# Start-up order of the sync load queue and of GpSimd's pad zeroing and first weight splits

A Trainium2 kernel in raw Bass, reviewed for correctness before it was run.

## The reference

~~~python
import jax, jax.numpy as jnp
from jax import lax
import numpy as np
import math
D_MODEL = 1024
BATCH = 1
SEQ = 1024
DEPTH = 1
N_ATTN_HEADS = 8
HEAD_DIM = 64
ATTN_WIDTH = N_ATTN_HEADS * HEAD_DIM
CONV_GROUPS = 8
CONV_WIDTH = 512
CONV_K = 3
D_FF = 4 * D_MODEL
PLE_DIM = 256
Q_BLOCK = 128
EPS = 1e-6
SPLIT_SIZES = (ATTN_WIDTH, ATTN_WIDTH, ATTN_WIDTH, CONV_WIDTH, CONV_WIDTH, CONV_WIDTH, D_MODEL, D_MODEL)
SPLIT_POINTS = tuple(int(v) for v in np.cumsum(SPLIT_SIZES)[:-1])
D_IN = sum(SPLIT_SIZES)
def rms_norm(x, g):
    xf = x.astype(jnp.float32)
    var = jnp.mean(xf * xf, axis=-1, keepdims=True)
    return (xf * lax.rsqrt(var + EPS) * g.astype(jnp.float32)).astype(x.dtype)
def stick_breaking_attention(q, k, v):
    b, h, s, dh = q.shape
    nblk = s // Q_BLOCK
    scale = dh ** -0.5
    kf = k.astype(jnp.float32)
    vf = v.astype(jnp.float32)
    q_blocks = q.reshape(b, h, nblk, Q_BLOCK, dh).transpose(2, 0, 1, 3, 4)
    key_pos = jnp.arange(s, dtype=jnp.int32)
    starts = jnp.arange(nblk, dtype=jnp.int32) * Q_BLOCK
    def block(args):
        qb, start = args
        z = jnp.einsum('bhqd,bhkd->bhqk', qb.astype(jnp.float32), kf) * scale
        q_pos = start + jnp.arange(Q_BLOCK, dtype=jnp.int32)
        causal = key_pos[None, :] < q_pos[:, None]
        log_beta = jax.nn.log_sigmoid(z)
        log_keep = jnp.where(causal, log_beta - z, 0.0)
        between = lax.cumsum(log_keep, axis=3, reverse=True) - log_keep
        w = jnp.where(causal, jnp.exp(log_beta + between), 0.0)
        return jnp.einsum('bhqk,bhkd->bhqd', w, vf)
    out = lax.map(block, (q_blocks, starts))
    return out.transpose(1, 2, 0, 3, 4).reshape(b, h, s, dh).astype(q.dtype)
def causal_depthwise_conv(u, w):
    c = u.shape[-1]
    return lax.conv_general_dilated(
        u, w[:, None, :].astype(u.dtype), window_strides=(1,),
        padding=((CONV_K - 1, 0),), dimension_numbers=('NWC', 'WIO', 'NWC'),
        feature_group_count=c)
def first_inputs(seed: int = 0) -> dict:
    key = jax.random.key(seed)
    ks = jax.random.split(key, 20)
    f32 = jnp.float32
    def nrm(k, shape, fan_in):
        return jax.random.normal(k, shape, f32) * (fan_in ** -0.5)
    def gain(k, shape):
        return jnp.ones(shape, f32) + 0.05 * jax.random.normal(k, shape, f32)
    return {
        'x': jax.random.normal(ks[0], (BATCH, SEQ, D_MODEL), f32),
        'p': jax.random.normal(ks[1], (DEPTH, BATCH, SEQ, PLE_DIM), f32),
        'g_pre_mix': gain(ks[2], (DEPTH, D_MODEL)),
        'w_in': nrm(ks[3], (DEPTH, D_MODEL, D_IN), D_MODEL),
        'b_gate': 0.1 * jax.random.normal(ks[4], (DEPTH, 2 * D_MODEL), f32),
        'w_conv': nrm(ks[5], (DEPTH, CONV_K, CONV_WIDTH), CONV_K),
        'w_attn_out': nrm(ks[6], (DEPTH, ATTN_WIDTH, D_MODEL), ATTN_WIDTH),
        'w_conv_out': nrm(ks[7], (DEPTH, CONV_WIDTH, D_MODEL), CONV_WIDTH),
        'w_o': nrm(ks[8], (DEPTH, D_MODEL, D_MODEL), D_MODEL),
        'g_post_mix': gain(ks[9], (DEPTH, D_MODEL)),
        'g_pre_mlp': gain(ks[10], (DEPTH, D_MODEL)),
        'w_up': nrm(ks[11], (DEPTH, D_MODEL, D_FF), D_MODEL),
        'w_down': nrm(ks[12], (DEPTH, D_FF, D_MODEL), D_FF),
        'g_post_mlp': gain(ks[13], (DEPTH, D_MODEL)),
        'g_ple': gain(ks[14], (DEPTH, D_MODEL)),
        'w_ple_gate': nrm(ks[15], (DEPTH, D_MODEL, D_MODEL), D_MODEL),
        'w_ple_proj': nrm(ks[16], (DEPTH, PLE_DIM, D_MODEL), PLE_DIM),
    }
def first_block(x, p, g_pre_mix, w_in, b_gate, w_conv, w_attn_out, w_conv_out, w_o,
              g_post_mix, g_pre_mlp, w_up, w_down, g_post_mlp, g_ple, w_ple_gate, w_ple_proj):
    bsz, seq, _ = x.shape
    for i in range(DEPTH):
        h = rms_norm(x, g_pre_mix[i])
        proj = h @ w_in[i]
        q, k, v, cb, cc, cu, ga, gc = jnp.split(proj, SPLIT_POINTS, axis=-1)
        def heads(t):
            return t.reshape(bsz, seq, N_ATTN_HEADS, HEAD_DIM).transpose(0, 2, 1, 3)
        o = stick_breaking_attention(heads(q), heads(k), heads(v))
        o = o.transpose(0, 2, 1, 3).reshape(bsz, seq, ATTN_WIDTH)
        y_attn = o @ w_attn_out[i]
        y_conv = (cb * causal_depthwise_conv(cc * cu, w_conv[i])) @ w_conv_out[i]
        gates = jax.nn.sigmoid(jnp.concatenate([ga, gc], axis=-1) + b_gate[i])
        gate_attn, gate_conv = jnp.split(gates, 2, axis=-1)
        mixed = (gate_attn * y_attn + gate_conv * y_conv) @ w_o[i]
        x = x + rms_norm(mixed, g_post_mix[i])
        h = rms_norm(x, g_pre_mlp[i])
        f = jnp.square(jax.nn.relu(h @ w_up[i])) @ w_down[i]
        x = x + rms_norm(f, g_post_mlp[i])
        ple_gate = jax.nn.sigmoid(rms_norm(x, g_ple[i]) @ w_ple_gate[i])
        x = x + ple_gate * (p[i] @ w_ple_proj[i])
    return x
DEPTH_2 = 2
N_MEM = 256
BLOCK_Q = 128
MIX_WIDTH = D_MODEL
MEM_WIDTH = D_MODEL // 4
MAIN_WIDTH = MIX_WIDTH - MEM_WIDTH
MEM_HEADS = 4
MEM_DIM = MEM_WIDTH // MEM_HEADS
MLA_V = 64
MLA_HEADS = MAIN_WIDTH // MLA_V
MLA_NOPE = 64
MLA_ROPE = 32
MLA_QK = MLA_NOPE + MLA_ROPE
Q_LORA = 384
KV_LORA = 256
ROPE_THETA = 10000.0
MAX_POS_OFFSET = 4096
FOX_DIM = 64
FOX_HEADS = MAIN_WIDTH // FOX_DIM
N_A = (DEPTH_2 + 1) // 2
N_B = DEPTH_2 // 2
A_IN = Q_LORA + KV_LORA + MLA_ROPE + MEM_WIDTH + MIX_WIDTH
B_IN = 3 * MAIN_WIDTH + FOX_HEADS + MEM_WIDTH + MIX_WIDTH
def rms_norm_2(x, g):
    xf = x.astype(jnp.float32)
    y = xf * lax.rsqrt(jnp.mean(xf * xf, axis=-1, keepdims=True) + EPS)
    return (y * g.astype(jnp.float32)).astype(x.dtype)
def split_cols(a, sizes):
    idx = np.cumsum(sizes)[:-1].tolist()
    return jnp.split(a, idx, axis=-1)
def rope(x, pos):
    half = x.shape[-1] // 2
    inv = ROPE_THETA ** (-jnp.arange(half, dtype=jnp.float32) / half)
    ang = pos.astype(jnp.float32)[..., None] * inv
    if x.ndim == 4:
        ang = ang[:, :, None, :]
    cos, sin = jnp.cos(ang), jnp.sin(ang)
    x1 = x[..., :half].astype(jnp.float32)
    x2 = x[..., half:].astype(jnp.float32)
    return jnp.concatenate([x1 * cos - x2 * sin, x2 * cos + x1 * sin], axis=-1).astype(x.dtype)
def causal_block_attention(q, k, v, scale, log_f_cum=None):
    B, S, H, Dk = q.shape
    nb = S // BLOCK_Q
    qb = q.reshape(B, nb, BLOCK_Q, H, Dk).swapaxes(0, 1)
    blk = jnp.arange(nb)
    key_pos = jnp.arange(S)
    if log_f_cum is not None:
        f_t = log_f_cum.transpose(0, 2, 1)
        fb = jnp.moveaxis(f_t.reshape(B, H, nb, BLOCK_Q), 2, 0)
        xs = (blk, qb, fb)
    else:
        xs = (blk, qb)
    def one_block(args):
        i, q_i = args[0], args[1]
        s = jnp.einsum('bqhd,bkhd->bhqk', q_i, k,
                       preferred_element_type=jnp.float32) * scale
        if log_f_cum is not None:
            s = s + (args[2][..., None].astype(jnp.float32) - f_t[:, :, None, :].astype(jnp.float32))
        q_pos = i * BLOCK_Q + jnp.arange(BLOCK_Q)
        mask = key_pos[None, :] <= q_pos[:, None]
        s = jnp.where(mask, s, -jnp.inf)
        p = jax.nn.softmax(s, axis=-1)
        return jnp.einsum('bhqk,bkhd->bqhd', p.astype(v.dtype), v)
    out = lax.map(one_block, xs)
    return out.swapaxes(0, 1).reshape(B, S, H, v.shape[-1])
def memory_attention(q, k, v):
    s = jnp.einsum('bshd,bmhd->bhsm', q, k,
                   preferred_element_type=jnp.float32) * (MEM_DIM ** -0.5)
    p = jax.nn.softmax(s, axis=-1)
    return jnp.einsum('bhsm,bmhd->bshd', p.astype(v.dtype), v)
def mla_mixer(c_q, c_kv, k_r, pos, q_norm, kv_norm, w_q_up, w_kv_up):
    B, S, _ = c_q.shape
    q = (rms_norm_2(c_q, q_norm) @ w_q_up).reshape(B, S, MLA_HEADS, MLA_QK)
    q_nope, q_rope = q[..., :MLA_NOPE], rope(q[..., MLA_NOPE:], pos)
    kv = (rms_norm_2(c_kv, kv_norm) @ w_kv_up).reshape(B, S, MLA_HEADS, MLA_NOPE + MLA_V)
    k_nope, v = kv[..., :MLA_NOPE], kv[..., MLA_NOPE:]
    k_rope = jnp.broadcast_to(rope(k_r, pos)[:, :, None, :], (B, S, MLA_HEADS, MLA_ROPE))
    qf = jnp.concatenate([q_nope, q_rope], axis=-1)
    kf = jnp.concatenate([k_nope, k_rope], axis=-1)
    out = causal_block_attention(qf, kf, v, MLA_QK ** -0.5)
    return out.reshape(B, S, MAIN_WIDTH)
def fox_mixer(q, k, v, f_logit, b_f):
    B, S, _ = q.shape
    log_f = jax.nn.log_sigmoid(f_logit.astype(jnp.float32) + b_f.astype(jnp.float32))
    log_f_cum = jnp.cumsum(log_f, axis=1)
    qh = q.reshape(B, S, FOX_HEADS, FOX_DIM)
    kh = k.reshape(B, S, FOX_HEADS, FOX_DIM)
    vh = v.reshape(B, S, FOX_HEADS, FOX_DIM)
    out = causal_block_attention(qh, kh, vh, FOX_DIM ** -0.5, log_f_cum)
    return out.reshape(B, S, MAIN_WIDTH)
def second_inputs(seed: int = 0) -> dict:
    key = jax.random.key(seed)
    ks = jax.random.split(key, 16)
    f32 = jnp.float32
    def nrm(k, shape, fan_in):
        return jax.random.normal(k, shape, f32) * (fan_in ** -0.5)
    def gain(k, shape):
        return 1.0 + 0.01 * jax.random.normal(k, shape, f32)
    x = jax.random.normal(ks[0], (BATCH, SEQ, D_MODEL), f32)
    mem = jax.random.normal(ks[1], (BATCH, N_MEM, D_MODEL), f32)
    positions = (jax.random.randint(ks[2], (BATCH, 1), 0, MAX_POS_OFFSET, dtype=jnp.int32)
                 + jnp.arange(SEQ, dtype=jnp.int32)[None, :])
    return {
        "x": x,
        "mem": mem,
        "positions": positions,
        "norm_pre": gain(ks[3], (DEPTH_2, D_MODEL)),
        "norm_post": gain(ks[4], (DEPTH_2, D_MODEL)),
        "mem_norm": gain(ks[5], (D_MODEL,)),
        "w_mem_kv": nrm(ks[6], (DEPTH_2, D_MODEL, 2 * MEM_WIDTH), D_MODEL),
        "w_out": nrm(ks[7], (DEPTH_2, MIX_WIDTH, D_MODEL), MIX_WIDTH),
        "w_in_a": nrm(ks[8], (N_A, D_MODEL, A_IN), D_MODEL),
        "q_norm_a": gain(ks[9], (N_A, Q_LORA)),
        "kv_norm_a": gain(ks[10], (N_A, KV_LORA)),
        "w_q_up_a": nrm(ks[11], (N_A, Q_LORA, MLA_HEADS * MLA_QK), Q_LORA),
        "w_kv_up_a": nrm(ks[12], (N_A, KV_LORA, MLA_HEADS * (MLA_NOPE + MLA_V)), KV_LORA),
        "w_in_b": nrm(ks[13], (N_B, D_MODEL, B_IN), D_MODEL),
        "b_f": jax.random.uniform(ks[14], (N_B, FOX_HEADS), f32, 1.0, 4.0),
    }
def second_block(x, mem, positions, norm_pre, norm_post, mem_norm, w_mem_kv, w_out,
              w_in_a, q_norm_a, kv_norm_a, w_q_up_a, w_kv_up_a, w_in_b, b_f):
    B, S, _ = x.shape
    M = mem.shape[1]
    mem_n = rms_norm_2(mem, mem_norm)
    h = x
    for i in range(DEPTH_2):
        j = i // 2
        hn = rms_norm_2(h, norm_pre[i])
        mkv = (mem_n @ w_mem_kv[i]).reshape(M, 2, MEM_HEADS, MEM_DIM) if False else \
            (mem_n @ w_mem_kv[i]).reshape(B, M, 2, MEM_HEADS, MEM_DIM)
        k_m, v_m = mkv[:, :, 0], mkv[:, :, 1]
        if i % 2 == 0:
            proj = hn @ w_in_a[j]
            c_q, c_kv, k_r, q_m, gate = split_cols(
                proj, [Q_LORA, KV_LORA, MLA_ROPE, MEM_WIDTH, MIX_WIDTH])
            main = mla_mixer(c_q, c_kv, k_r, positions, q_norm_a[j], kv_norm_a[j],
                             w_q_up_a[j], w_kv_up_a[j])
        else:
            proj = hn @ w_in_b[j]
            q, k, v, f_logit, q_m, gate = split_cols(
                proj, [MAIN_WIDTH, MAIN_WIDTH, MAIN_WIDTH, FOX_HEADS, MEM_WIDTH, MIX_WIDTH])
            main = fox_mixer(q, k, v, f_logit, b_f[j])
        mem_out = memory_attention(q_m.reshape(B, S, MEM_HEADS, MEM_DIM), k_m, v_m)
        y = jnp.concatenate([main, mem_out.reshape(B, S, MEM_WIDTH)], axis=-1) * jax.nn.silu(gate)
        h = h + rms_norm_2(y @ w_out[i], norm_post[i])
    return h
def setup_inputs(seed=0):
    out = dict(first_inputs(seed))
    for name, value in second_inputs(seed + 1).items():
        if name != "x":
            out[name + "_2"] = value
    return out
def reference(
    x, p, g_pre_mix, w_in, b_gate, w_conv, w_attn_out, w_conv_out, w_o, g_post_mix, g_pre_mlp,
    w_up, w_down, g_post_mlp, g_ple, w_ple_gate, w_ple_proj, mem_2, positions_2, norm_pre_2,
    norm_post_2, mem_norm_2, w_mem_kv_2, w_out_2, w_in_a_2, q_norm_a_2, kv_norm_a_2, w_q_up_a_2,
    w_kv_up_a_2, w_in_b_2, b_f_2,
):
    x = first_block(
        x, p, g_pre_mix, w_in, b_gate, w_conv, w_attn_out, w_conv_out, w_o, g_post_mix,
        g_pre_mlp, w_up, w_down, g_post_mlp, g_ple, w_ple_gate, w_ple_proj,
    )
    return second_block(
        x, mem_2, positions_2, norm_pre_2, norm_post_2, mem_norm_2, w_mem_kv_2, w_out_2,
        w_in_a_2, q_norm_a_2, kv_norm_a_2, w_q_up_a_2, w_kv_up_a_2, w_in_b_2, b_f_2,
    )
_drawn_inputs = setup_inputs
def setup_inputs(seed=0):
    import zlib
    import numpy as np
    out = dict(_drawn_inputs(seed))
    spreads = {}
    factors = {'g_ple': 8.0,
     'norm_pre_2': 5.145,
     'norm_post_2': 7.744,
     'mem_norm_2': 8.0,
     'q_norm_a_2': 8.0,
     'kv_norm_a_2': 8.0}
    for name, (base, spread) in spreads.items():
        noise = np.random.default_rng([zlib.crc32(name.encode()), seed]).standard_normal(out[name].shape)
        drawn = base * np.exp(spread * noise) if base else spread * noise
        out[name] = __import__('jax').numpy.asarray(drawn.astype(out[name].dtype))
    for name, factor in factors.items():
        out[name] = (out[name] * factor).astype(out[name].dtype)
    return out
~~~

## The kernel before

This version passed the check below.

Parts that the change does not touch are left out, as marked.

~~~python
from contextlib import ExitStack
import numpy as np
import concourse.bass as bass
from concourse import mybir
F32 = mybir.dt.float32
F32R = mybir.dt.float32r
I32 = mybir.dt.int32
ALU = mybir.AluOpType
ACT = mybir.ActivationFunctionType
AX = mybir.AxisListType
P = 128
S = 1024
D = 1024
KT = D // P
HALF = 512
N_MEM = 256
EPS = 1e-6
SB_PAIRS = 4
CONV_TILES = 4
FF = 4 * D
FF_CHUNK = 256
MLA_HEADS = 12
FOX_PAIRS = 6
MAIN_TILES = 6
SCALE_64 = 64.0 ** -0.5
SCALE_MLA = 96.0 ** -0.5
NEG = -float(2.0 ** 100)
UNIT = 4096
UNITS = 27
C_ID, C_ONE, C_TRI, C_REST = 0, 128, 256, 384
C_MASK01, C_CAP, C_NEG = 512, 768, 1024
C_HEAD = 1536
C_INV, C_OFF, C_SIGN, C_SHIFT = 1548, 1549, 1550, 1551
C_EPS = 1552
C_QH, C_QL, C_QONE, C_KH, C_KL, C_KONE = 1553, 1554, 1555, 1556, 1557, 1558
N_CONST = 1560
V_PRE, V_POST, V_MLP, V_POSTMLP, V_PLE = 0, 8, 16, 24, 32
V_PRE2, V_POST2, V_MEM = 40, 56, 72
V_QN, V_KVN = 80, 83
V_BGA, V_BGC = 85, 93
V_CONV = 101
V_BF = 113
N_VEC = 114
N_SLABS = {"sb": 3 * SB_PAIRS, "conv": 3 * CONV_TILES, "mix": 3 * KT, "wo": KT,
# ... lines 45 to 47 left out
TOTAL_SLABS = sum(N_SLABS.values())
MEM_SLAB = sum(N_SLABS[k] for k in ("sb", "conv", "mix", "wo", "mlp", "ple")) + 2
# ... lines 50 to 60 left out
def program(nc, wall, vecs, consts, xt, pt, memt, pos, spill_x, spill_o, spill_out, spill_gate, out):
    ctx = ExitStack()
    def sb(name, shape, dt):
        return ctx.enter_context(nc.sbuf_tensor(name, shape, dt))
    def sem(name):
        return ctx.enter_context(nc.semaphore(name))
# ... lines 67 to 74 left out
    neg_flat = neg_r[:, :, :].rearrange("p a b -> p (a b)")
    raw = sb("raw", [P, 2, KT, P], F32)
    wh = sb("wh", [P, 2, KT, P], F32R)
    wl = sb("wl", [P, 2, KT, P], F32R)
    with nc.sbuf_tensor("xold_t", [P, KT, S], F32) as xold_t, nc.sbuf_tensor("z_t", [P, KT, S], F32) as z_t:
        pass
    with ExitStack() as second:
        qa2_h, qa2_l, ka2_h, ka2_l = (second.enter_context(nc.sbuf_tensor(n, [P, S], F32R))
                                      for n in ("qa2_h", "qa2_l", "ka2_h", "ka2_l"))
        v1_b = second.enter_context(nc.sbuf_tensor("v1_b", [P, 8, P], F32R))
        vl_a, vl_b = (second.enter_context(nc.sbuf_tensor(n, [P, 8, 64], F32R)) for n in ("vl_a", "vl_b"))
        dg = second.enter_context(nc.sbuf_tensor("dg", [P, 2, HALF], F32R))
        inv = [second.enter_context(nc.sbuf_tensor(f"inv{i}", [P, HALF], F32)) for i in range(2)]
# ... lines 88 to 93 left out
    def at(unit, name, shape, dt, extra=0):
        with ExitStack() as s:
            if unit or extra:
                s.enter_context(nc.sbuf_tensor(name + "_below", [P, unit * UNIT // 4 + extra // 4], F32))
            t = s.enter_context(nc.sbuf_tensor(name, shape, dt))
# ... lines 99 to 183 left out
    ps = ctx.enter_context(nc.psum_tensor("ps", [P, 2, S], F32))
    aux = ctx.enter_context(nc.psum_tensor("aux", [P, 2, HALF], F32))
    row = aux[:, :, :].rearrange("p a b -> p (a b)")
    ob = ctx.enter_context(nc.psum_tensor("ob", [P, 2, HALF], F32))
    init_in, p_in, m_in, pos_in, xold_in = map(sem, ("init_in", "p_in", "m_in", "pos_in", "xold_in"))
    x_in = [sem(f"x_in{k}") for k in range(KT)]
    raw_in, out_in = [sem(f"raw_in{i}") for i in range(2)], [sem(f"out_in{i}") for i in range(4)]
    ot_out, spill_done, end_out = map(sem, ("ot_out", "spill_done", "end_out"))
    w_high, w_split, slab_begun, work_done = map(sem, ("w_high", "w_split", "slab_begun", "work_done"))
    work_free = [sem(f"work_free{i}") for i in range(2)]
    act_end, dve_end, act_chain, dve_chain = map(sem, ("act_end", "dve_end", "act_chain", "dve_chain"))
    const_ready, pads_ready, acc_ready = map(sem, ("const_ready", "pads_ready", "acc_ready"))
    high_ready, tile_ready, tile_split = map(sem, ("high_ready", "tile_ready", "tile_split"))
    sq_ready, sq_used, rt_ready, rs_ready = map(sem, ("sq_ready", "sq_used", "rt_ready", "rs_ready"))
    msq_ready, macc_ready, mstat_done = map(sem, ("msq_ready", "macc_ready", "mstat_done"))
    nt_ready, nh_ready, norm_ready = map(sem, ("nt_ready", "nh_ready", "norm_ready"))
    upd_ready, final_ready = map(sem, ("upd_ready", "final_ready"))
    ln_ready, sp_ready, sph_ready, spl_ready = map(sem, ("ln_ready", "sp_ready", "sph_ready", "spl_ready"))
    tri_done, d_ready, pwh_ready, pwl_ready = map(sem, ("tri_done", "d_ready", "pwh_ready", "pwl_ready"))
    av_done, oh_ready, o_ready = map(sem, ("av_done", "oh_ready", "o_ready"))
    abs_ready, ea_ready, pw_ready, rest_done = map(sem, ("abs_ready", "ea_ready", "pw_ready", "rest_done"))
    z_done, z_free, piece_done, piece_free = map(sem, ("z_done", "z_free", "piece_done", "piece_free"))
    op_left, o_in, conv_made = map(sem, ("op_left", "o_in", "conv_made"))
    nm_ready, pn_ready, pt_done = map(sem, ("nm_ready", "pn_ready", "pt_done"))
    pth_ready, ptl_ready, oa_done, oa_taken = map(sem, ("pth_ready", "ptl_ready", "oa_done", "oa_taken"))
    table_ready, sin_ready, qn_ready, rope_ready = map(sem, ("table_ready", "sin_ready", "qn_ready", "rope_ready"))
    rope_made = sem("rope_made")
    row_done, ple_ready, gate_tile = map(sem, ("row_done", "ple_ready", "gate_tile"))
    mx_done, mx_free, dg_ready = map(sem, ("mx_done", "mx_free", "dg_ready"))
    st_done, ex_ready, ph_ready, pl_ready, at_done = map(sem, ("st_done", "ex_ready", "ph_ready", "pl_ready", "at_done"))
    ls_ready, inv_ready, ot_made = map(sem, ("ls_ready", "inv_ready", "ot_made"))
    q_done, kv_done, vt_done = map(sem, ("q_done", "kv_done", "vt_done"))
    qh_ready, ql_ready, kvf_ready, kh_ready, kl_ready, vh_ready, vl_ready = \
        map(sem, ("qh_ready", "ql_ready", "kvf_ready", "kh_ready", "kl_ready", "vh_ready", "vl_ready"))
    fpiece_done, fpiece_free = map(sem, ("fpiece_done", "fpiece_free"))
    ms_done, ms_free = map(sem, ("ms_done", "ms_free"))
    fq_ready, fk_ready, fbias_ready, fqx_ready, fkx_ready, fvh_ready, fvl_ready = \
        map(sem, ("fq_ready", "fk_ready", "fbias_ready", "fqx_ready", "fkx_ready", "fvh_ready", "fvl_ready"))
    gate_out, gate_in = [sem(f"gate_out{i}") for i in range(2)], sem("gate_in")
    silu_ready, mem_o_in, g_made = map(sem, ("silu_ready", "mem_o_in", "g_made"))
    block = ctx.enter_context(nc.Block())
    def barrier(eng, t, me):
        eng.drain().then_inc(me, 1)
        n = t.next("end")
        eng.wait_ge(act_end, n)
        eng.wait_ge(dve_end, n)
    SB_UNITS = []
    for pair in range(SB_PAIRS):
        for chunk in range(2):
            for kb in range(4 * chunk + 3, -1, -1):
                first = min(max(kb * P - chunk * HALF, 0), HALF - 256)
                SB_UNITS.append((pair, chunk, kb, first, HALF - first))
    NU = len(SB_UNITS)
    SB_PIECES = {0: ("vt", 0, 8), 1: ("q", 0, 2), 2: ("q", 2, 4), 3: ("q", 4, 6), 4: ("q", 6, 8), 5: ("k", 0, 2),
                 6: ("k", 2, 4), 7: ("k", 4, 6), 8: ("k", 6, 8), 9: ("v", 0, 3), 10: ("v", 3, 6), 11: ("v", 6, 8)}
    Z_SLOT, PIECE_SLOT = 0, 1
    def sb_piece(step):
        pair, u = divmod(step, NU // SB_PAIRS)
        if pair < SB_PAIRS and u in SB_PIECES:
            piece, a, b = SB_PIECES[u]
            pair += piece != "vt"
            if 0 < pair < SB_PAIRS or (pair == SB_PAIRS and piece != "vt"):
                return piece, a, b, pair, 4 * (pair - 1) + ("q", "k", "v", "vt").index(piece)
        return None, 0, 0, 0, 0
    def first_of_chunk(u):
        return SB_UNITS[u][2] == 4 * SB_UNITS[u][1] + 3
    MEM_STEPS, MEM_SLOT, MEM_TURN, FOX_SLOT = 16, 0, 1, 1
    A_PIECES = ["cq0", "cq1", "cq2", "ckv0", "ckv1"] + [f"gate{m}" for m in range(5)]
    A_UNITS = len(A_PIECES) * KT // MEM_STEPS
    def a_units(step):
        return [divmod(u, KT) for u in range(A_UNITS * step, A_UNITS * (step + 1))] if step < MEM_STEPS else []
    def a_pieces(step):
        return [A_PIECES[p] for p, k in a_units(step) if k == KT - 1]
    B_PARTS = {1 + 4 * i + j: (piece, 2 * j, 2 * j + 2) for i, piece in enumerate(("q", "k", "v")) for j in range(4)}
    B_PARTS[14] = ("vt", 0, 8)
    B_ACT = {1: "shift", 2: "abs", 3: "exp", 4: "ln", 9: "q", 10: "k", 15: "vt", 16: "v"}
    B_DVE_FIRST = {1: "ones", 5: "out q", 7: "ones v", 9: "out k", 10: "bias row low", 11: "key row", 12: "low q", 13: "out v",
                   16: "other key row"}
    B_DVE_LAST = {5: "log", 6: "scan", 7: "high", 8: "low", 9: "bias row", 10: "key base", 11: "bias", 13: "low k"}
    HEAD_TILES = [(c, kb, max(kb * P - c * HALF, 0)) for c in range(2) for kb in range(4 * c + 4)]
    N_HT = len(HEAD_TILES)
    AV_LAG, MLA_LEAD, FOX_LEAD = 2, 5, 5
    LATENT, MLA_MAX, FOX_MAX = 1, 0, 0
    MLA_LAST = (MLA_HEADS - 1) * N_HT
    A_ORDER = (0, 1, 2, 3, 4, 7, 6, 5)
    Y_STEPS = {MLA_LAST + i: m for i, m in ((0, 0), (1, 1), (2, 2), (4, 3), (5, 4), (7, 7), (9, 6))}
    G_STEPS = {2 * N_HT * (p + 1) + AV_LAG + 2: p for p in range(MLA_HEADS // 2 - 1)}
    G_STEPS.update({MLA_LAST - 2: 7, MLA_LAST - 1: 6})
    G_ORDER = (0, 1, 2, 3, 4, 7, 6, 5)
    FETCH_STEP = MLA_LAST - N_HT + 6
    def maximum_of(step, lead, heads):
        h, i = divmod(step + lead, N_HT)
        return (h, i) if i < 8 and h < heads else (None, None)
    def last_of_chunk(u, heads):
        return 0 <= u < heads * N_HT and HEAD_TILES[u % N_HT][1] == 4 * HEAD_TILES[u % N_HT][0] + 3
    FOX_AHEAD = 5
    FOX_PARTS = {a + i: (piece, *ks) for a, piece in ((0, "v"), (9, "q"), (16, "k"))
                 for i, ks in enumerate(((0, 2), (2, 3), (3, 4), (4, 5), (5, 6), (6, 8)))}
    FOX_PARTS[7] = ("vt", 0, 8)
    FOX_OUT = {5: "v", 7: "vt", 14: "q", 21: "k"}
    def fox_number(piece, pair):
        return 4 * pair + (("v", "vt", "q", "k") if pair else ("q", "k", "v", "vt")).index(piece)
    def fox_step(step, table):
        pair, c = divmod(step + FOX_AHEAD, 2 * N_HT)
        return (table[c], pair + 1) if c in table and pair + 1 < FOX_PAIRS else (None, 0)
    FOX_ACT = {2: ("q", 1), 3: ("k", 1), 5: ("v", 1), 13: ("q", 2), 15: ("v", 2), 17: ("k", 2)}
    FOX_DVE = {2: ("bias", 1), 3: ("q", 1), 4: ("k", 1), 6: ("v", 1), 14: ("bias", 2), 15: ("q", 2), 16: ("v", 2), 18: ("k", 2)}
    def fox_build(step, table):
        pair, j = divmod(step, 2 * N_HT)
        if step >= 0 and j in table:
            what, ahead = table[j]
            if 2 * pair + ahead < 2 * FOX_PAIRS:
                return what, 2 * pair + ahead
        return None, 0
    def widths(keys):
        return [(0, min(keys, HALF))] + ([(HALF, keys)] if keys > HALF else [])
    LO, HI = slice(0, 64), slice(64, P)
    @block.sync
    def _(sp):
        sp.dma_start(con[:], consts).then_inc(init_in, 16)
        sp.dma_start(vec[:], vecs).then_inc(init_in, 16)
        sp.dma_start(raw[:, 0, :, :], wall[0]).then_inc(raw_in[0], 16)
        for k in range(KT):
            sp.dma_start(x_t[:, k, :], xt[k * P:(k + 1) * P, :]).then_inc(x_in[k], 16)
        sp.dma_start(raw[:, 1, :, :], wall[1]).then_inc(raw_in[1], 16)
        with sp.Fori(1, TOTAL_SLABS // 2) as i:
            for s in range(2):
                sp.wait_ge(w_split, 2 * i + s - 1)
                sp.dma_start(raw[:, s, :, :], wall[bass.ds(2 * i + s, 1)].rearrange("a p k m -> (a p) k m")).then_inc(raw_in[s], 16)
        if TOTAL_SLABS % 2:
            sp.wait_ge(w_split, TOTAL_SLABS - 2)
            sp.dma_start(raw[:, 0, :, :], wall[TOTAL_SLABS - 1]).then_inc(raw_in[0], 16)
        for k in range(KT):
            sp.wait_ge(final_ready, k + 1)
            sp.dma_start(out[k * P:(k + 1) * P, :], x_t[:, k, :]).then_inc(end_out, 16)
        sp.wait_ge(end_out, 16 * KT)
    @block.gpsimd
    def _(pool):
        def split(s, slab_words):
            loaded, begun, high = slab_words
            pool.wait_ge(raw_in[s], loaded)
            if begun is not None:
                pool.wait_ge(slab_begun, begun)
            pool.tensor_tensor(wh[:, s, :, :], raw[:, s, :, :], ones.unsqueeze(1).broadcast_to([P, KT, P]), ALU.mult).then_inc(w_high, 1)
            pool.wait_ge(w_high, high)
            pool.tensor_tensor(wl[:, s, :, :], raw[:, s, :, :], wh[:, s, :, :].bitcast(F32), ALU.subtract).then_inc(w_split, 1)
        for i in range(2):
            for q in pads[i]:
                pool.memset(q[HI, 0, :].bitcast(F32), 0.0)
                zeroed = pool.memset(q[LO, 1, :].bitcast(F32), 0.0)
        zeroed.then_inc(pads_ready, 1)
        pool.wait_ge(pads_ready, 1)
        for s in range(2):
            split(s, (16, None, s + 1))
        for a, b in ((2, MEM_SLAB), (MEM_SLAB + 8, TOTAL_SLABS)):
            assert a % 2 == 0
            with pool.Fori(a // 2, b // 2) as i:
                for s in range(2):
                    split(s, (16 * i + 16, 2 * i + s, 2 * i + s + 1))
        if TOTAL_SLABS % 2:
            last = TOTAL_SLABS - 1
            split(0, (8 * last + 16, last, last + 1))
    @block.tensor
    def _(pe):
        t = Tally()
        def work():
            w = t.take("work")
            if w >= 2:
                pe.wait_ge(work_free[w % 2], w // 2)
            return w, w % 2
        def evacuated(w):
            pe.wait_ge(work_free[w % 2], w // 2 + 1)
        def slab():
            s = t.take("slab")
            pe.wait_ge(w_split, s + 1)
            t.fresh = True
            return s % 2
        def proj(w, sl, ks, rh, rl, n=S, ready=None, read=None):
            halves = [(a, min(a + HALF, n)) for a in range(0, n, HALF)]
            for i, k in enumerate(ks):
                if ready:
                    ready(i)
                for j, (lw, r) in enumerate(((wh, rh), (wh, rl), (wl, rh))):
                    for a, b in halves:
                        m = pe.matmul(ps[:, w, a:b], lw[:, sl, k, :], r[:, i, a:b],
                                      start=(i == 0 and j == 0), stop=(i == len(ks) - 1 and j == 2))
                        if t.fresh:
                            m.then_inc(slab_begun, 1)
                            t.fresh = False
                if read is not None and k != ks[-1]:
                    m.then_inc(read, 1)
            m.then_inc(work_done, 1)
        def product(ks, rh, rl, n=S, ready=None, sl=None, read=None):
            sl = slab() if sl is None else sl
            w, slot = work()
            proj(slot, sl, ks, rh, rl, n, ready, read)
            return w
        def two_products(rh, rl, ready, begun=True, between=None, lead=0, order=tuple(range(KT))):
            if not lead:
                slabs, slots = [slab(), slab()], [work()[1], work()[1]]
            else:
                slabs, slots = [slab()], [work()[1]]
            t.fresh = False
            def tile(i, at_k):
                k = order[at_k]
                for j, (lw, r) in enumerate(((wh, rh), (wh, rl), (wl, rh))):
                    for a in (0, HALF):
                        m = pe.matmul(ps[:, slots[i], a:a + HALF], lw[:, slabs[i], k, :], r[:, k, a:a + HALF],
                                      start=(at_k == 0 and j == 0), stop=(at_k == KT - 1 and j == 2))
                        if j == a == 0 and at_k == (0, KT - 1)[i] and (i == 1 or not begun):
                            m.then_inc(slab_begun, 1)
                if at_k == KT - 1:
                    m.then_inc(work_done, 1)
                    if between and i == 0:
                        between()
            for k in range(lead):
                ready(k)
                tile(0, k)
            if lead:
                slabs.append(slab())
                slots.append(work()[1])
                t.fresh = False
            for k in range(lead):
                tile(1, k)
            for k in range(lead, KT):
                ready(k)
                for i in range(2):
                    tile(i, k)
        def transposes(src, n, slab_next=False):
            w, slot = work()
            for j in range(n):
                m = pe.transpose(ps[:, slot, j * P:(j + 1) * P], src[:, j * P:(j + 1) * P], ident)
                if j == 0 and slab_next:
                    m.then_inc(slab_begun, 1)
            m.then_inc(work_done, 1)
            return w
        def clear_sums(bank):
            return pe.matmul(ob[:, bank, 0:8], zero_r[:, :].bitcast(F32), ones[:, 0:8], start=True, stop=True, skip_group_check=True)
        def column_sums(src, n, bank):
            for j in range(n // P):
                m = pe.matmul(ob[:, bank, j:j + 1], src[:, j * P:(j + 1) * P], ones[:, 0:1],
                              start=False, stop=True, skip_group_check=True)
            return m
        def square_sums(k, ktiles, n, bank=0):
            pe.wait_ge(sq_ready, t.next(sq_ready))
            if k == 0:
                clear_sums(bank)
            column_sums(sq[t.take("sq") % 2], n, bank).then_inc(sq_used, 1)
        def tile_sums(ktiles, n, bank=0, slab_next=False):
            first = t.take("sq", ktiles)
            t.take(sq_ready, ktiles)
            m = clear_sums(bank)
            if slab_next:
                m.then_inc(slab_begun, 1)
            if ktiles > 2:
                pe.wait_ge(sq_used, first + ktiles - 1)
                column_sums(acc if ktiles == KT else cq_acc, n, bank)
            for i in range(first + max(ktiles - 1, 0) if ktiles > 2 else first, first + ktiles):
                pe.wait_ge(sq_ready, i + 1)
                column_sums(sq[i % 2], n, bank).then_inc(sq_used, 1)
        def sums_so_far(ktiles, late, bank=0):
            t.sq_first = t.take("sq", ktiles)
            t.take(sq_ready, ktiles)
            clear_sums(bank)
            pe.wait_ge(sq_used, t.sq_first + ktiles - late)
# ... lines 449 to 451 left out
            column_sums(sq[(t.sq_first + k) % 2], S, bank).then_inc(sq_used, 1)
        def with_late_sums(wait_tile, late=2):
            def ready(k):
                if k == KT - late:
                    sums_so_far(KT, late)
                elif k > KT - late:
                    late_sum(k - 1)
                if k == KT - 1:
                    late_sum(k)
                wait_tile(k)
            return ready
        def norm_row(n, slab_next=False):
            pe.wait_ge(rs_ready, t.next(rs_ready))
            for j in range(n // P):
                m = pe.transpose(row[:, j * P:(j + 1) * P], rs[:, j:j + 1].broadcast_to([P, P]), ident)
                if j == 0 and slab_next:
                    m.then_inc(slab_begun, 1)
            m.then_inc(row_done, 1)
        def norm_stats(ktiles, n, slab_next=False):
            tile_sums(ktiles, n)
            norm_row(n, slab_next)
        def with_sums(make):
            for m in range(KT):
                make(m)
            tile_sums(KT, S)
        def norm_tiles(ktiles):
            base = t.take(norm_ready, ktiles)
            return lambda i: pe.wait_ge(norm_ready, base + i + 1)
        pe.wait_ge(init_in, 32)
        pe.wait_ge(const_ready, 1)
        t.take("sq", KT)
        t.take(sq_ready, KT)
        clear_sums(0)
        pe.wait_ge(acc_ready, 1)
        column_sums(acc, S, 0).then_inc(sq_used, 1)
        norm_row(S)
        ready = norm_tiles(KT)
        def sb_project(piece, pair):
            if piece == "vt":
                evacuated(t.now("work") - 1)
                transposes(vts[pair % 2], 8)
            else:
                product(range(KT), hh, hl)
        def sb_part(step):
            piece, a, b, pair, number = sb_piece(step)
            if not piece:
                return
            if a == 0:
                if number > 0:
                    pe.wait_ge(piece_free, number)
                if piece != "vt":
                    t.sb_slab = slab()
            for k in range(a, b):
                if piece == "vt":
                    m = pe.transpose(ps[:, PIECE_SLOT, k * P:(k + 1) * P], vts[pair % 2][:, k * P:(k + 1) * P], ident)
                    continue
                for j, (lw, r) in enumerate(((wh, hh), (wh, hl), (wl, hh))):
                    for c in range(0, S, HALF):
                        m = pe.matmul(ps[:, PIECE_SLOT, c:c + HALF], lw[:, t.sb_slab, k, :], r[:, k, c:c + HALF],
                                      start=(k == 0 and j == 0), stop=(k == KT - 1 and j == 2))
                        if t.fresh:
                            m.then_inc(slab_begun, 1)
                            t.fresh = False
            if b == KT:
                m.then_inc(piece_done, 1)
        def logits(u):
            pair, chunk, kb, first, n = SB_UNITS[u]
            if u > 0:
                pe.wait_ge(z_free, u)
                if u % (NU // SB_PAIRS) == 0:
                    pe.wait_ge(piece_free, 4 * (pair - 1) + 2)
            k, q = ks[pair % 2], pads[pair % 2]
            for h in range(2):
                for j, (a, b) in enumerate(((0, 0), (1, 0), (0, 1))):
                    q0 = chunk * HALF + first
                    m = pe.matmul(ps[:, Z_SLOT, h * HALF:h * HALF + n], k[a][:, kb * P:(kb + 1) * P],
                                  q[b][:, h, q0:q0 + n], start=(j == 0), stop=(j == 2))
            m.then_inc(z_done, 1)
        def suffix(u, tri):
            first, n = SB_UNITS[u][3:]
            for h in range(2):
                for r in (sp_h[u % 2], sp_l[u % 3]):
                    m = pe.matmul(aux[:, h, first:first + n], tri[:, :], r[:, h, 0:n],
                                  start=False, stop=True, skip_group_check=True)
            return m
        def clear(banks):
            for h in range(2):
                m = pe.matmul(banks[:, h, :], zero_r[:, :], neg_flat, start=True, stop=True, skip_group_check=True)
            return m
        def av(u):
            pair, chunk, kb, first, n = SB_UNITS[u]
            pe.wait_ge(pwl_ready, u + 1)
            if first_of_chunk(u):
                if t.now("chunks") > 0:
                    pe.wait_ge(o_ready, t.now("chunks"))
                t.take("chunks")
                if chunk == 0 and pair > 0:
                    pe.wait_ge(piece_free, 4 * pair)
                clear(ob)
            v = vs[pair % 2]
            for h in range(2):
                for a, r in ((0, pw_h), (1, pw_h), (0, pw_l[u % 3])):
                    m = pe.matmul(ob[0:64, h, first:first + n], v[a][:, kb, h * 64:(h + 1) * 64], r[:, h, 0:n],
                                  start=False, stop=True, skip_group_check=True)
            m.then_inc(av_done, 1)
        two_products(hh, hl, ready, begun=False)
        for piece in ("v", "vt"):
            sb_project(piece, 0)
        for w in (t.now("work") - 2, t.now("work") - 1):
            evacuated(w)
        pe.wait_ge(pads_ready, 1)
        logits(0)
        clear(aux)
        for step in range(NU + 3):
            if step >= 3:
                av(step - 3)
            if 2 <= step < NU + 1:
                u = step - 2
                pe.wait_ge(d_ready, u + 1)
                if first_of_chunk(u + 1):
                    clear(aux).then_inc(rest_done, 1)
                else:
                    suffix(u, rest_r).then_inc(rest_done, 1)
            sb_part(step)
            if step + 1 < NU:
                logits(step + 1)
            if 1 <= step <= NU:
                pe.wait_ge(spl_ready, step)
                suffix(step - 1, tri_r).then_inc(tri_done, 1)
        pe.wait_ge(z_free, NU)
        pe.wait_ge(piece_free, 4 * (SB_PAIRS - 1) + 3)
        for j in range(1, CONV_TILES):
            for _ in range(3):
                product(range(KT), hh, hl)
        for m in range(KT):
            product(range(KT), hh, hl)
            product(range(KT), hh, hl)
            sl = slab()
            product(range(4), o_h, o_l, sl=sl, ready=(lambda i: pe.wait_ge(o_in, 32)) if m == 0 else None)
            product(range(4, 8), c_h, c_l, sl=sl,
                    ready=(lambda i: pe.wait_ge(tile_split, CONV_TILES)) if m == 0 else None)
        t.take(tile_split, CONV_TILES)
        def from_split(ktiles):
            base = t.take(tile_split, ktiles)
            return lambda i: pe.wait_ge(tile_split, base + i + 1)
        ready = from_split(KT)
        with_sums(lambda m: product(range(KT), hh, hl, ready=ready if m == 0 else None))
        norm_row(S, slab_next=True)
        ready = with_late_sums(norm_tiles(KT), 4)
        nch = FF // FF_CHUNK
        for c in range(nch + 1):
            if c == 0:
                two_products(hh, hl, ready, between=lambda: norm_row(S))
            elif c < nch:
                for j in range(2):
                    product(range(KT), hh, hl)
            if c > 0:
                b = t.take(tile_split, 2)
                for q in range(2):
                    sl = slab()
                    for m in range(4):
                        product([2 * m, 2 * m + 1], f_h[(c - 1) % 2], f_l[(c - 1) % 2], sl=sl,
                                ready=(lambda i: pe.wait_ge(tile_split, b + i + 1)) if q == m == 0 else None)
        ready = from_split(2)
        for m in range(KT):
            if m % 4 == 0:
                sl = slab()
            product([2 * (m % 4), 2 * (m % 4) + 1], p_h, p_l, sl=sl, ready=ready)
            ready = None
            if m == 0:
                tile_sums(KT, S)
                ready = lambda i: norm_row(S) if i else None
        pe.matmul(ob[:, 1, 0:8], zero_r[:, :].bitcast(F32), ones[:, 0:8], start=True, stop=True,
                  skip_group_check=True).then_inc(slab_begun, 1)
        two_products(hh, hl, with_late_sums(norm_tiles(KT)), between=lambda: norm_row(S), lead=3)
        for m in range(2, KT):
            product(range(KT), hh, hl, ready=(lambda i: norm_row(N_MEM) if i == 5 else None) if m == 4 else None,
                    read=gate_tile if m == KT - 1 else None)
            if m == 2:
                pe.wait_ge(macc_ready, 1)
                clear_sums(1)
                column_sums(m_acc, N_MEM, 1).then_inc(mstat_done, 1)
        mready, ready = norm_tiles(KT), norm_tiles(KT)
        product(range(KT), hh, hl, ready=with_late_sums(ready))
        product(range(KT), hh, hl, ready=lambda i: norm_row(S) if i == 1 else None)
        def memory_product(ready=None):
            return product(range(KT), m_h, m_l, n=N_MEM, ready=ready)
        def memory_turned(ws):
            for j in range(2):
                evacuated(ws[j])
                transposes(mv[j], 2)
        memory_product(mready)
        memory_product()
        ws = [memory_product() for _ in range(2)]
        memory_product()
        memory_turned(ws)
        memory_product()
        memory_turned([memory_product() for _ in range(2)])
        def mem_scores(layer, n, dst):
            h, c = divmod(n, 4)
            if n > 0:
                pe.wait_ge(ms_free, 2 * (MEM_STEPS * layer + n))
            for qi in range(2):
                q0 = c * 256 + qi * P
                (qh, ql), (kh, kl) = [q[:, h % 2, q0:q0 + P] for q in pads[h // 2]], (km_h[layer], km_l[layer])
                for j, (l, r) in enumerate(((qh, kh), (qh, kl), (ql, kh))):
                    m = pe.matmul(dst[:, qi * N_MEM:(qi + 1) * N_MEM], l, r[:, h // 2, :], start=(j == 0), stop=(j == 2),
                                  skip_group_check=True)
            m.then_inc(ms_done, 1)
        def mem_turn(n):
            pe.wait_ge(pn_ready, t.next(pn_ready, 2))
            g = t.take("pt")
            if g >= 1:
                pe.wait_ge(ptl_ready, g)
            for kb in range(2):
                for qi in range(2):
                    m = pe.transpose(aux[:, MEM_TURN, kb * 256 + qi * P:kb * 256 + (qi + 1) * P],
                                     prob[n % 2][qi][:, kb * P:(kb + 1) * P], ident)
            m.then_inc(pt_done, 1)
            return g
        def mem_values(layer, n, g):
# ... lines 673 to 775 left out
        def softmax(heads, mx, max_operands, max_ready, parts, parts_ready, value_operands, value_ready, dgs):
            T, M, G = t.take("tiles", heads * N_HT), t.take("maxima", 8 * heads), t.take("sums", 2 * heads)
# ... lines 778 to 934 left out
    def _(act):
# ... lines 936 to 1164 left out
        def slab_high(j):
            n = MEM_SLAB + j
            act.wait_ge(raw_in[n % 2], 16 * (n // 2) + 16)
            act.wait_ge(slab_begun, n)
            copy(wh[:, n % 2, :, :], raw[:, n % 2, :, :]).then_inc(w_high, 1)
        def keys_out(layer, j):
            w, slot = work()
# ... lines 1172 to 1319 left out
        def softmax(heads, lead, dgs, sums):
            T, M, G = t.take("tiles", heads * N_HT), t.take("maxima", 8 * heads), t.take("sums", 2 * heads)
# ... lines 1322 to 1469 left out
    def _(dve):
# ... lines 1471 to 1528 left out
        def update(ysrc, xsrc, dst, gain, ready=upd_ready, low_part=None, squares=None):
# ... lines 1530 to 1537 left out
            for k in range(1, KT):
# ... lines 1539 to 1542 left out
                if squares:
                    squares(k - 1)
        def zero_pads(pads):
            for q in pads:
                dve.memset(q[HI, 0, :].bitcast(F32), 0.0)
# ... lines 1548 to 1561 left out
        dve.memset(ones_r[:, :].bitcast(F32), 1.0).then_inc(const_ready, 1)
        add = square_adder(KT, 0, acc_ready)
        for k in range(1, KT):
            add(k)
# ... lines 1566 to 1754 left out
        dve.wait_ge(tile_ready, tiles + KT)
        zero_pads(pads[0] + pads[1])
        norm_row(S)
        chain(dve.tensor_copy(a_row[:, :], row[:, :]))
# ... lines 1759 to 1768 left out
        def slab_low(j):
            n = MEM_SLAB + j
            dve.wait_ge(w_high, n + 1)
            low(wl[:, n % 2, :, :], raw[:, n % 2, :, :], wh[:, n % 2, :, :]).then_inc(w_split, 1)
        def keys_out(layer, j):
            w, slot = work()
# ... lines 1775 to 1921 left out
        def softmax(heads, lead, mx, sums, ot_free):
            T, M, G = t.take("tiles", heads * N_HT), t.take("maxima", 8 * heads), t.take("sums", 2 * heads)
# ... lines 1924 to 2158 left out
def constants():
# ... lines 2160 to 2179 left out
    c[64:, C_INV] = np.tile(inv, 4)
# ... lines 2181 to 2184 left out
def kernel(**inputs):
# ... lines 2186 to 2188 left out
    arrays = {
        "wall": weight_stream(a["w_in"][0], a["w_attn_out"][0], a["w_conv_out"][0], a["w_o"][0], a["w_up"][0],
                              a["w_down"][0], a["w_ple_gate"][0], a["w_ple_proj"][0], a["w_mem_kv_2"], a["w_out_2"],
                              a["w_in_a_2"][0], a["w_q_up_a_2"][0], a["w_kv_up_a_2"][0], a["w_in_b_2"][0]),
# ... lines 2193 to 2203 left out
    args = [nc.dram_tensor(n, v.shape, mybir.dt.from_np(v.dtype), kind="ExternalInput").ap() for n, v in arrays.items()]
    args.append(nc.dram_tensor("spill_x", [P, KT, S], F32).ap())
    args.append(nc.dram_tensor("spill_o", [SB_PAIRS, P, 2, S], F32).ap())
    args.append(nc.dram_tensor("spill_out", [KT, P, S], F32).ap())
    args.append(nc.dram_tensor("spill_gate", [KT, P, S], F32).ap())
    args.append(nc.dram_tensor("out_t", [D, S], F32, kind="ExternalOutput").ap())
# ... lines 2210 to 2213 left out
~~~

## The change

The change shortens the start of the kernel. Both first weight slabs are now loaded ahead of the activation tiles, and GpSimd clears only the first pair's query pads before it splits them. The second pair's pads are cleared later, after both splits and after the first sum of squares is finished. The tensor engine now waits for both clearings before the first logits.

~~~diff
--- before.py
+++ after.py
@@ -301,12 +301,12 @@
     @block.sync
     def _(sp):
         sp.dma_start(con[:], consts).then_inc(init_in, 16)
         sp.dma_start(vec[:], vecs).then_inc(init_in, 16)
-        sp.dma_start(raw[:, 0, :, :], wall[0]).then_inc(raw_in[0], 16)
+        for s in range(2):
+            sp.dma_start(raw[:, s, :, :], wall[s]).then_inc(raw_in[s], 16)
         for k in range(KT):
             sp.dma_start(x_t[:, k, :], xt[k * P:(k + 1) * P, :]).then_inc(x_in[k], 16)
-        sp.dma_start(raw[:, 1, :, :], wall[1]).then_inc(raw_in[1], 16)
         with sp.Fori(1, TOTAL_SLABS // 2) as i:
             for s in range(2):
                 sp.wait_ge(w_split, 2 * i + s - 1)
                 sp.dma_start(raw[:, s, :, :], wall[bass.ds(2 * i + s, 1)].rearrange("a p k m -> (a p) k m")).then_inc(raw_in[s], 16)
@@ -326,16 +326,20 @@
                 pool.wait_ge(slab_begun, begun)
             pool.tensor_tensor(wh[:, s, :, :], raw[:, s, :, :], ones.unsqueeze(1).broadcast_to([P, KT, P]), ALU.mult).then_inc(w_high, 1)
             pool.wait_ge(w_high, high)
             pool.tensor_tensor(wl[:, s, :, :], raw[:, s, :, :], wh[:, s, :, :].bitcast(F32), ALU.subtract).then_inc(w_split, 1)
-        for i in range(2):
+        def zero_pads(i):
             for q in pads[i]:
                 pool.memset(q[HI, 0, :].bitcast(F32), 0.0)
                 zeroed = pool.memset(q[LO, 1, :].bitcast(F32), 0.0)
-        zeroed.then_inc(pads_ready, 1)
-        pool.wait_ge(pads_ready, 1)
+            zeroed.then_inc(pads_ready, 1)
+            pool.wait_ge(pads_ready, i + 1)
+        zero_pads(0)
         for s in range(2):
             split(s, (16, None, s + 1))
+        pool.wait_ge(w_split, 2)
+        pool.wait_ge(acc_ready, 1)
+        zero_pads(1)
         for a, b in ((2, MEM_SLAB), (MEM_SLAB + 8, TOTAL_SLABS)):
             assert a % 2 == 0
             with pool.Fori(a // 2, b // 2) as i:
                 for s in range(2):
@@ -558,9 +562,9 @@
         for piece in ("v", "vt"):
             sb_project(piece, 0)
         for w in (t.now("work") - 2, t.now("work") - 1):
             evacuated(w)
-        pe.wait_ge(pads_ready, 1)
+        pe.wait_ge(pads_ready, 2)
         logits(0)
         clear(aux)
         for step in range(NU + 3):
             if step >= 3:
~~~

## The check

The check is the build for the chip, then a run in the instruction-level simulator with its race detector on. The run must end, and the outputs must be finite and agree with the reference within bounds. The ways it can end:

A. it passes
B. a data race: two accesses to the same memory (SBUF, PSUM or DRAM) that nothing orders, a PSUM bank conflict among them
C. a semaphore race: a wait that different increments can meet, or an increment or clear that is not ordered with a wait and can change what the wait sees
D. deadlock or hang: instructions wait on each other for ever, whether the build finds the cycle, the simulator stops, or the run times out
E. NaN or inf turns up in an output or on the way
F. wrong values: finite, but they differ from the reference by more than the check allows
G. a read of memory that was never written or still holds another tile's data, or an access out of bounds
H. the build refuses the kernel: no space, an operand or instruction that the hardware rules do not allow, or a check of the builder such as low-precision accumulation
I. the chip stops the program with an error

## The review, before the run

**pads[1], the place that deserves the least trust.** Its clearing moves from the head of the GpSimd stream to after `pool.wait_ge(w_split, 2)` and `pool.wait_ge(acc_ready, 1)`. Three questions follow.

1. Can the tensor engine read the pads too early? The first reader is `logits(u)` through `pads[pair % 2]`. `pe.wait_ge(pads_ready, 2)` stands before `logits(0)`, and pair 1 comes later in the same stream. The second increment follows `zero_pads(1)`, so both pairs are covered.

2. Can an evacuation collide with the late memset?
   - The memsets touch `q[HI, 0, :]` and `q[LO, 1, :]`. Real queries must occupy the other two blocks, on other partitions.
   - Pair 1's query piece is projected at steps 1 to 4, after the tensor engine's wait. Its evacuation through `piece_done` is therefore ordered after the memset.
   - Only work from slabs 0 and 1 (pair 0's first two projections) can run beside the memset. That work fills pair 0's buffers.
   - Slab 2 is split after `zero_pads(1)` in GpSimd's order, so everything downstream of it is also ordered.

3. Does another tensor share those bytes, since the arena overlays buffers?
   - The old code cleared them at time zero with no wait. Any start-up buffer there (`x_t`, `sq`, `acc`) would already have been an unordered write.
   - The zeros also had to survive from then through pair 3. No tensor can therefore write that area between the start and the end of the attention phase.
   - The layout is unchanged, so a later clearing inside that window meets nobody.
   - DVE's later `zero_pads(pads[0] + pads[1])` and other reuse come after the tensor engine's wait.

**pads_ready counts.** Each `zero_pads(i)` increments once, on its last memset. GpSimd waits for 1 and then 2, and the tensor engine waits for 2. A wait for 1 elsewhere would still be met by pads[0].

**acc_ready.** DVE raises it through `square_adder(KT, 0, acc_ready)`. The tensor engine already waits for 1 before its first projection, so the increment cannot depend on projections. The squares need `x_in`, and all eight x loads are issued before SP's `Fori`. GpSimd's new wait therefore closes no cycle: slabs 0 and 1 are already split when it blocks. SP, which waits on `w_split` for 1 and 2, is not held.

**w_split.** GpSimd's two initial splits bring it to 2. GpSimd alone raises it at this stage, so `pool.wait_ge(w_split, 2)` can be met only by its own work.

**raw and raw_in.**
- Each half still gets exactly one initial load, with 16 on its own semaphore. The splits wait for 16.
- The first loop trip, i = 1, reloads half 0 after `w_split` reaches 1 and half 1 after it reaches 2. GpSimd waits for 32 on each. There is no overwrite in flight.
- `wall[s]` has the shape of the old `wall[0]` and `wall[1]` loads.

**con.** GpSimd's split reads `ones` with no visible wait on `init_in`. The constants load and the slab 0 load keep their relative order, and slab 0 gates the first split as before. The accepted version had the same dependence. Moving slab 1 ahead of x does not weaken it.

**wh and wl.** Slab 1 is split earlier, into halves nobody has used yet. Later rewrites still wait on `slab_begun`, with the same loop words `2 * i + s`.

**PSUM, numerics and build rules.** No matmul, bank, dtype or operand changes. The memsets are the same instructions through `bitcast(F32)`. `zeroed` and `i` are local Python names inside `zero_pads`, and DVE's function of that name is in another scope. No allocation is added.

Leftover doubt: the hidden body of `square_adder`, and any hidden wait on `pads_ready`.

Chances: A 93%, B 3%, C 1%, D 1%, E 0.3%, F 0.7%, G 0.5%, H 0.4%, I 0.1%.

Forecast: A

## The result

The version passed the check. It also gave the right result on a Trainium2 chip.

## An earlier try

An earlier version of this change failed with a data race:

~~~text
RaceCondition: Serialization hazard (Pool instruction with Q7 core 4 writing SBUF partitions 64-79 then Pool instruction with Q7 core 0 writing SBUF partitions 64-79): the earlier instruction is Pool instruction #13 and engine Pool is only synchronized with Pool instructions through #12 when the current instruction issues; two Q7 cores both reading, or both writing, the same 16 SBUF partitions at the same time can corrupt data and hang the Pool engine (seen on trn2 hardware). Make the Pool engine wait for the earlier instruction's completion before it issues the current one.
Earlier instruction:
I-122 :  PL TensorTensor wait:S[w_high]>=2 out=[dt.float32r@wl_set+1024:[[2048, 128], [1, 1024]]] in=[dt.float32@raw_set+1024:[[2048, 128], [1, 1024]], dt.float32@wh_set+1024:[[2048, 128], [1, 1024]]] op=AluOpType.subtract  update:S[w_split]++1
Current instruction:
I-124 :  PL Memset wait:S[acc_ready]>=1 out=[dt.float32@qp_h1_set+131072:[[2048, 64], [1, 1024]]] mode=Const constant=0 
~~~

From that version to this one:

~~~diff
--- before.py
+++ after.py
@@ -330,18 +330,19 @@
         def zero_pads(i):
             for q in pads[i]:
                 pool.memset(q[HI, 0, :].bitcast(F32), 0.0)
                 zeroed = pool.memset(q[LO, 1, :].bitcast(F32), 0.0)
             zeroed.then_inc(pads_ready, 1)
             pool.wait_ge(pads_ready, i + 1)
         zero_pads(0)
         for s in range(2):
             split(s, (16, None, s + 1))
+        pool.wait_ge(w_split, 2)
         pool.wait_ge(acc_ready, 1)
         zero_pads(1)
         for a, b in ((2, MEM_SLAB), (MEM_SLAB + 8, TOTAL_SLABS)):
             assert a % 2 == 0
             with pool.Fori(a // 2, b // 2) as i:
                 for s in range(2):
                     split(s, (16 * i + 16, 2 * i + s, 2 * i + s + 1))
         if TOTAL_SLABS % 2:
             last = TOTAL_SLABS - 1
~~~

## Which parts matter

Each of these was run through the same check:

- the change without its part at lines 305 to 308 (from `sp.dma_start(raw[:, 0, :, :], wall[0]).then_inc(raw_in[0], 16)`) of the kernel before: passed the check
- the change without its part at lines 562 to 562 (from `pe.wait_ge(pads_ready, 1)`) of the kernel before: passed the check

## Why

**The Pool engine against itself: the narrow place, as the earlier try shows.**
- In the old order all pad memsets came first, with `pool.wait_ge(pads_ready, 1)` between them and the first split. After that Pool issued only 128-partition splits. The move puts a 64-partition memset directly behind a split, and later another split behind the block of memsets.
- The earlier try had only `pool.wait_ge(acc_ready, 1)` at the first of these joints and failed there. I-122 is the subtract of `split` for s = 1: it waits for `w_high` 2 and writes `wl` from offset 1024, the second half. I-124 is the first memset of `zero_pads(1)`: its offset 131072 with row 2048 is partition 64, which is `q[HI, 0, :]`.
- By the tool's message, core 4 writes partitions 64-79 for the subtract and core 0 writes the same partitions for the memset. The two instructions touch different tensors. The hazard is two cores on one group of 16 partitions.
- The Trainium skill's "GPSIMD Engine Reference" says that consecutive Pool instructions are no barrier between cores. `acc_ready` comes from DVE and says nothing about Pool's own subtract.
- `pool.wait_ge(w_split, 2)` closes it. Pool's two initial subtracts are the only increments at that stage; DVE's `slab_low` increments concern slabs from `MEM_SLAB` on. So the value 2 means the second subtract has finished.

**The return from memset to split.** The same pattern arises the other way round when the `Fori` starts. There the memset that starts at another partition than the split is `q[HI, 0, :]`, one before the last; the last one, `q[LO, 1, :]`, starts at partition 0 as the split does. Its first split waits on `raw_in` and `slab_begun`, and neither is raised by Pool. What separates them is `pool.wait_ge(pads_ready, i + 1)` inside the helper, which is 2 on the second call. A constant 1 there would already be met and would leave the joint open (not run). The join from `zero_pads(0)` to the first split is held by the value 1, as in the old code.

**The tensor engine's reads of pads[1].** `pe.wait_ge(pads_ready, 2)` states the order plainly, but the run that left the wait at 1 also passed. The code shows why.
- `two_products` takes slabs 0 and 1, so the product for "v" takes slab 2 and waits for `w_split` 3.
- Pool raises that value only in the first trip of its `Fori`, after its wait for `pads_ready` 2.
- "v" precedes `logits(0)`, so the clearing is already ordered before every logit and before the later projection of pair 1's queries.

**Loads.** Each half of `raw` gets one initial load on its own semaphore. Trip i = 1 reloads half 0 after `w_split` 1 and half 1 after 2, and Pool then waits for 32. The run without the reordering passed too, so correctness does not depend on it.

**No cycle through acc_ready.** Pool's wait stands after both initial splits. SP issues all x loads before its `Fori`, and the tensor engine itself waits for `acc_ready` before its first projection. The body of `square_adder` is not printed; the passing run settles that it does not wait for Pool's later work.

**Not settled.** No run dropped `acc_ready`. The old version cleared pads[1] without it and passed, so nothing shown requires it for memory order. No run shows any time saved.

## On a chip

The version gave the right result on a Trainium2 chip, but a run with right values does not prove that no two Q7 cores could overlap; for that the evidence is the race detector's pass. The tool's message says such an overlap can corrupt data and hang the Pool engine on trn2 hardware. Nothing shown says whether the new order is faster there.

## The review in hindsight

The forecast was right. The step that holds best is "Slab 2 is split after `zero_pads(1)` in GpSimd's order, so everything downstream of it is also ordered"; the run with the tensor engine's wait left at 1 bears it out.

There is a real flaw. The review treats `pool.wait_ge(w_split, 2)` only as a count: it "can be met only by its own work". It never asks why Pool needs to wait for its own subtract, although the earlier try shows that this line separates a pass from a data race. Its pads section looks at other engines and at shared bytes, not at a hazard between Pool's own instructions in different tensors. It also leaves `pool.wait_ge(pads_ready, i + 1)` at "GpSimd waits for 1 and then 2" without naming the joint it protects.

A hint stood in the code: memsets on `q[HI, 0, :]` beside splits over all 128 partitions, with a wait at each change of shape. The skill page warns that Pool instructions do not order the cores. The exact core assignment, core 0 writing from partition 64, came only from the tool's message.

## What to carry to other kernels

When Pool instructions are moved, compare each one with every earlier Pool instruction that Pool has not yet waited for, not just its direct neighbour, and look for partition ranges that start differently, even if they touch unrelated tensors. Two Q7 cores may then work on the same 16 partitions. Put a wait on the earlier Pool instruction's own completion between them, since a wait on another engine's semaphore need not order Pool against itself. Check the joint out of the moved block as well as the joint into it.
